# A change to a kernel

A Trainium2 kernel in Tile. Each change is traced through the code before it is run; then its result is given, and at the end why.

## The inputs

From the reference program:

~~~python
D_MODEL = 1024
BATCH = 1
SEQ = 256
DEPTH = 2
HEAD_DIM = 64
NSA_HEADS = 8
NSA_KV_GROUPS = 2
NSA_CMP_BLOCK = 32
NSA_CMP_STRIDE = 16
NSA_CMP_HIDDEN = 128
NSA_SEL_BLOCK = 64
NSA_TOP_N = 16
NSA_WINDOW = 512
MOBA_HEADS = 8
MOBA_BLOCK = 256
MOBA_TOP_K = 3
GLA_HEADS = 4
GLA_DK = D_MODEL // (2 * GLA_HEADS)
GLA_DV = D_MODEL // GLA_HEADS
GLA_GATE_RANK = 16
GLA_TAU = 16.0
GLA_CHUNK = 64
Q_BLOCK = 32
LN_EPS = 1e-5
DEEPNORM_ALPHA = (2.0 * DEPTH) ** 0.25
DEEPNORM_BETA = (8.0 * DEPTH) ** -0.25
NEG = -1e30
FORCE_BONUS = 1e4
NSA_W = NSA_HEADS * HEAD_DIM
NSA_KV_W = NSA_KV_GROUPS * HEAD_DIM
MOBA_W = MOBA_HEADS * HEAD_DIM
MIX_W = NSA_W + MOBA_W
EVEN_SPLITS = (NSA_W, 6 * NSA_KV_W, 3 * NSA_HEADS, NSA_W, MOBA_W, MOBA_W, MOBA_W, MOBA_W)
EVEN_IN = sum(EVEN_SPLITS)
ODD_SPLITS = (GLA_HEADS * GLA_DK, GLA_HEADS * GLA_DK, GLA_HEADS * GLA_DV, GLA_GATE_RANK, GLA_HEADS * GLA_DV)
ODD_IN = sum(ODD_SPLITS)
kernel_name = "nsa_moba_gla_deepnorm_hybrid"
def setup_inputs(seed: int = 0) -> dict:
    key = jax.random.key(seed)
    ks = jax.random.split(key, 16)
    NE = (DEPTH + 1) // 2
    NO = DEPTH // 2
    f32 = jnp.float32
    def nrm(k, shape, scale):
        return jax.random.normal(k, shape, f32) * scale
    L, hd, HID = NSA_CMP_BLOCK, HEAD_DIM, NSA_CMP_HIDDEN
    return {
        "x": jax.random.normal(ks[0], (BATCH, SEQ, D_MODEL), f32),
        "ev_w_in": nrm(ks[1], (NE, D_MODEL, EVEN_IN), D_MODEL ** -0.5),
        "ev_cmp_pos": nrm(ks[2], (NE, 2, L, hd), 0.02),
        "ev_cmp_w1": nrm(ks[3], (NE, 2, L * hd, HID), (L * hd) ** -0.5),
        "ev_cmp_b1": nrm(ks[4], (NE, 2, HID), 0.01),
        "ev_cmp_w2": nrm(ks[5], (NE, 2, HID, hd), HID ** -0.5),
        "ev_w_out": nrm(ks[6], (NE, MIX_W, D_MODEL), DEEPNORM_BETA * MIX_W ** -0.5),
        "ev_ln_g": 1.0 + nrm(ks[7], (NE, D_MODEL), 0.01),
        "ev_ln_b": nrm(ks[8], (NE, D_MODEL), 0.01),
        "od_w_in": nrm(ks[9], (NO, D_MODEL, ODD_IN), D_MODEL ** -0.5),
        "od_gate_w2": nrm(ks[10], (NO, GLA_GATE_RANK, GLA_HEADS * GLA_DK), GLA_GATE_RANK ** -0.5),
        "od_gate_b": nrm(ks[11], (NO, GLA_HEADS * GLA_DK), 0.1),
        "od_gn_g": 1.0 + nrm(ks[12], (NO, GLA_HEADS * GLA_DV), 0.01),
        "od_w_out": nrm(ks[13], (NO, GLA_HEADS * GLA_DV, D_MODEL), DEEPNORM_BETA * (GLA_HEADS * GLA_DV) ** -0.5),
        "od_ln_g": 1.0 + nrm(ks[14], (NO, D_MODEL), 0.01),
        "od_ln_b": nrm(ks[15], (NO, D_MODEL), 0.01),
    }
def setup_inputs(seed=0):
    import zlib
    import numpy as np
    out = dict(_drawn_inputs(seed))
    spreads = {}
    factors = {'ev_cmp_pos': 31.076,
     'ev_cmp_b1': 60.023,
     'ev_ln_g': 15.048,
     'ev_ln_b': 33.942,
     'od_gate_w2': 2.695,
     'od_gate_b': 6.244,
     'od_gn_g': 200.0,
     'od_ln_g': 189.898,
     'od_ln_b': 189.284}
    for name, (base, spread) in spreads.items():
        noise = np.random.default_rng([zlib.crc32(name.encode()), seed]).standard_normal(out[name].shape)
        drawn = base * np.exp(spread * noise) if base else spread * noise
        out[name] = __import__('jax').numpy.asarray(drawn.astype(out[name].dtype))
    for name, factor in factors.items():
        out[name] = (out[name] * factor).astype(out[name].dtype)
    return out
~~~

## The kernel

This version passes the check below. Parts that the changes do not touch are left out, as marked.

~~~python
from contextlib import ExitStack
import concourse.bass as bass
import concourse.tile as tile
from concourse import mybir
from concourse.masks import make_identity
F32 = mybir.dt.float32
F32R = mybir.dt.float32r
BF16 = mybir.dt.bfloat16
I8 = mybir.dt.int8
AF = mybir.ActivationFunctionType
ALU = mybir.AluOpType
AX = mybir.AxisListType
P = 128
D = 1024
S = 256
KC = D // P
NC = S // P
HD = 64
NH = 8
# ... lines 20 to 29 stand in the diff
BANKS = {'d': 3, 's': 2, 't': 2, 'o': 1}
ALPHA = 4.0 ** 0.25
EPS = 1e-5
TAU = 16.0
GH = 4
DV = 256
BIG = 1e30
def build(tc, I, out):
    nc = tc.nc
    V = nc.vector
    A = nc.scalar
    G = nc.gpsimd
    T = nc.tensor
    ENG = {"V": V, "G": G}
    uid = [0]
    def nm(s):
        uid[0] += 1
        return f"{s}_{uid[0]}"
    with ExitStack() as ctx:
        def pool(name, bufs=1, stack=ctx, **kw):
            return stack.enter_context(tc.tile_pool(name=name, bufs=bufs, **kw))
        cp = pool("cp")
# ... lines 52 to 55 left out
        def bank(tag):
            return ps.tile([P, 512], F32, tag=tag, bufs=BANKS[tag], name=nm(tag))
        def split_psum(hi, lo, src):
            A.copy(hi, src)
            V.tensor_sub(lo, src, hi.bitcast(F32))
        def cols(w, *parts):
            def pieces(half):
                out = []
                off = 0
                for c0, n in parts:
                    out.append((lambda r, o=off, n=n: r[:, :, o:o + n], w[:, 4 * half:4 * half + 4, c0:c0 + n]))
                    off += n
                return out
            return pieces
# ... lines 70 to 73 left out
        def add_w(pieces, n, paired=False, fine=False):
            plan.append((pieces, n, paired, fine))
            return len(plan) - 1
# ... lines 77 to 110 left out
        def weights(i, ahead=2):
            top = min(2 * len(plan), 2 * i + 2 + ahead)
            while len(loaded) < top:
                while len(raws) < min(2 * len(plan), len(loaded) + 5):
                    raws.append(load_w(*divmod(len(raws), 2)))
                loaded.append(split_w(*divmod(len(loaded), 2), raws[len(loaded)]))
            return loaded[2 * i:2 * i + 2]
# ... lines 118 to 120 left out
        def denseB(o, w, i, xt):
            xh, xl = xt
            s = slice(i * P, (i + 1) * P)
            terms = []
            for k in range(KC):
                wh, wl = (t[:, k % KH_, s] for t in w[k // KH_])
                terms += [(wh, xh[:, k]), (wh, xl[:, k]), (wl, xh[:, k])]
            products(o, terms)
        def denseA(o, w, c, xt):
            s = slice(c * P, (c + 1) * P)
            terms = []
            for k in range(KC):
                wh, wl = (t[:, k % KH_] for t in w[k // KH_])
                xh, xl = (t[:, k, s] for t in xt)
                terms += [(xh, wh), (xh, wl), (xl, wh)]
            products(o, terms)
# ... lines 137 to 139 left out
        def transpose_rows(src, c, xt, hs_=(0, 1), tag="t"):
            for h in hs_:
                pt = bank(tag)
# ... lines 143 to 149 left out
        def load_x(q, t, h, n):
            xd = I["x"][0].rearrange("(c p) d -> p c d", p=P)
            for c in range(NC):
                q.dma_start(t[c][:, h * n:(h + 1) * n], xd[:, c, h * n:(h + 1) * n])
        idle = cp.tile([P, 512], BF16, tag="lng", name="idle")
# ... lines 155 to 162 left out
        def new_x():
            return [cp.tile([P, D], F32, tag=f"x{c}", name=nm("x")) for c in range(NC)]
        x = new_x()
        load_x(nc.sync, x, 0, D // 2)
        ident = cp.tile([P, P], F32, name="ident")
# ... lines 168 to 171 left out
        lnb = {}
        def load_ln(which):
            for n in ("g", "b"):
                t = cp.tile([P, D], F32, tag="ln" + n, name=nm("ln" + n))
                nc.sync.dma_start(t, I[f"{which}_ln_{n}"].broadcast_to([P, D]))
                lnb[which, n] = t
        class LayerNorm:
            def __init__(self, xv, c, which):
                self.x, self.c, self.w = xv[c], c, which
                self.st = cp.tile([P, 4, 6], F32, tag="lnst", bufs=2, name=nm("lnst"))
# ... lines 182 to 186 left out
            def finish(self, dst):
# ... lines 188 to 193 left out
                if dst is None:
# ... lines 195 to 198 left out
                    G.tensor_tensor(x[:, sl], x[:, sl], b[:, sl], ALU.add)
                    for sl in qs[:3]:
                        V.scalar_tensor_tensor(x[:, sl], x[:, sl], mv[:, 0:1], g[:, sl], ALU.subtract, ALU.mult)
                        V.scalar_tensor_tensor(x[:, sl], x[:, sl], rs[:, 0:1], b[:, sl], ALU.mult, ALU.add)
                    return
                V.tensor_scalar(rs[:, 1:2], mv[:, 0:1], -1.0, None, ALU.mult)
                for sl in qs[:2]:
                    A.activation(x[:, sl], x[:, sl], AF.Identity, bias=rs[:, 1:2])
                    G.tensor_tensor(x[:, sl], x[:, sl], g[:, sl], ALU.mult)
                for sl in qs[2:]:
                    V.scalar_tensor_tensor(x[:, sl], x[:, sl], mv[:, 0:1], g[:, sl], ALU.subtract, ALU.mult)
                for sl in qs[2:] + qs[:2]:
                    V.scalar_tensor_tensor(x[:, sl], x[:, sl], rs[:, 0:1], b[:, sl], ALU.mult, ALU.add)
                    nc.sync.dma_start(dst[:, self.c, sl], x[:, sl])
        We = I["ev_w_in"][0].rearrange("(k p) n -> p k n", p=P)
        Wo = I["ev_w_out"][0]
        WoN = Wo[0:512].rearrange("(g t d) n -> g d t n", g=2, t=4)
        WoM = Wo[512:1024].rearrange("(k p) n -> p k n", p=P)
# ... lines 217 to 229 stand in the diff
            elif kind == "z":
                i_mix[step] = add_w(cols(We, (3352 + 256 * (j - 2), 256)), 256)
        i_eo = []
        for j in range(4):
            cs = slice(256 * j, 256 * j + 256)
            i_eo.append(add_w(lambda half, cs=cs: [(lambda r: r, WoM[:, :, cs])] if half else
                              [(lambda r, g=g: r[g * HD:(g + 1) * HD], WoN[g][:, :, cs]) for g in range(2)], 256))
        vt = lambda j: add_w(cols(Wd, (1024 + 260 * j, 260)), 260)
        i_gv = {j: vt(j) for j in (3, 0, 1)}
        i_gq, i_gk = [], []
        for j in range(2):
            i_gq.append(add_w(cols(Wd, (256 * j, 256)), 256))
            i_gk.append(add_w(cols(Wd, (512 + 256 * j, 256)), 256))
        i_gv[2] = vt(2)
        i_gz = [add_w(cols(Wd, (2064 + 256 * j, 256)), 256) for j in range(4)]
        i_oo = [add_w(cols(WoO, (256 * j, 256)), 256) for j in range(4)]
        raws.append(load_w(0, 0))
        load_x(nc.sync, x, 1, D // 2)
# ... lines 248 to 255 stand in the diff
        G.iota(distc, pattern=[[P, NC], [-16, 16]], base=-31, channel_multiplier=1,
               allow_small_or_imprecise_dtypes=True)
        ahead = cm.tile([P, S], F32, tag="kT2_1", name="ahead")
        b8 = ep.tile([P, NH, S], BF16, name="b8")
        V.tensor_scalar(ahead, dist, 0.0, 8.0 * BIG, ALU.min, ALU.mult)
        V.scalar_tensor_tensor(dist, dist, -4.0, ahead, ALU.mult, ALU.add)
        for h in range(NH):
            V.tensor_scalar(b8[:, h], dist, 2.0 ** -h, None, ALU.mult)
        aheadc = cm.tile([P, NC, 16], F32, name="aheadc")
        bc8 = ep.tile([P, NC, 4, 2, 16], F32, name="bc8")
        seen = ep.tile([P, NC], F32, name="seen")
        V.tensor_scalar(seen, distc[:, :, 0], 0.0, None, ALU.is_ge)
        V.tensor_scalar(aheadc, distc, 0.0, 8.0 * BIG, ALU.min, ALU.mult)
        V.scalar_tensor_tensor(distc, distc, -4.0, aheadc, ALU.mult, ALU.add)
        for t in range(4):
            for g in range(2):
                G.tensor_scalar(bc8[:, :, t, g, :], distc, 2.0 ** -(4 * g + t), None, ALU.mult)
        xt = new_xt()
        with tc.manual_schedule(engines={nc.tensor.engine, nc.scalar.engine, nc.vector.engine}):
# ... lines 275 to 285 left out
            loaded.append(split_w(0, 0, raws[0]))
            warm(1)
            for c in range(NC):
                if c == 1:
                    first((0, 1), False)
                transpose_rows(x[c], c, xt, (1,), "s")
            loaded.append(split_w(0, 1, raws[1]))
            first((0, 1), True)
            for k in range(2, KC, 2):
                first((k, k + 1), False)
                first((k, k + 1), True)
        halves = (slice(0, HD), slice(HD, P))
        def products2(outs, terms):
            for n, (a, b) in enumerate(terms):
                for g, o in enumerate(outs):
                    T.matmul(o, a[halves[g]], b[halves[g]], start=(n == 0), stop=(n == len(terms) - 1))
        KH = ep.tile([P, 2, S], F32R, name="KH")
        KL = ep.tile([P, 2, S], F32R, name="KL")
# ... lines 304 to 318 stand in the diff
        nc.sync.dma_start(rows[32:34, :], I["ev_cmp_b1"][0])
        nc.sync.dma_start(rows[34:42, :], I["od_gn_g"][0].rearrange("(a p) -> a p", p=P))
# ... lines 321 to 341 stand in the diff
                for r in range(2):
                    A.copy(kT2[r * HD:(r + 1) * HD, g, :], pv[g * HD:(g + 1) * HD, r, :])
            s = cm.tile([P, 16, 2, 16], F32, name=f"st{k}")
            G.memset(s[:, :, :, NCMP:], 0.0)
            pos = cst[:, 16 * k:16 * k + 16]
            for g in range(2):
                for u in range(2):
                    src = kT2[:, g, 8 * u:8 * u + 120].rearrange("p (n m) -> p m n", m=8)
# ... lines 350 to 470 stand in the diff
                    vs = slice(b * P + g * HD, b * P + (g + 1) * HD)
                    T.matmul(po[g * HD:(g + 1) * HD, P:S], Vn[:, 1, vs], pts[g][:, 2, b, :], start=False, stop=False,
                             tile_position=(0, g * HD), skip_group_check=True)
            for b in range(2):
                for g in range(2):
                    vs = slice(b * P + g * HD, b * P + (g + 1) * HD)
# ... lines 477 to 510 stand in the diff
        osb = {}
        def keep_o(k, po):
# ... lines 513 to 549 stand in the diff
        def level_mask(li):
            m = cp.tile([P, P], F32, tag="mask", name=nm("mask"))
            mc = cp.tile([P, 32], F32, tag="maskc", name=nm("maskc"))
            if li == 6:
                V.tensor_reduce(diag, ident.rearrange("p (a n) -> p n a", n=32), AX.X, ALU.add)
                return
            tc.keep_in_program_order(G.memset(m, 1.0))
            if li == 5:
                v = m.rearrange("p (n s) -> p n s", s=32)
                G.affine_select(v, v, [[-32, 4], [0, 32]], ALU.is_ge, 0.0, base=0, channel_multiplier=1)
                G.affine_select(m, m, [[1, P]], ALU.is_gt, 0.0, base=0, channel_multiplier=-1)
                G.affine_select(v, v, [[32, 4], [0, 32]], ALU.is_ge, 0.0, base=31, channel_multiplier=-1)
                V.tensor_reduce(mc, m.rearrange("p (a n) -> p n a", n=32), AX.X, ALU.add)
                V.tensor_copy(upper, mc)
                return
            s = 1 << li
            n = P // (2 * s)
            for q in range(2):
                v = m.rearrange("p (n two s) -> p n two s", two=2, s=s)[:, :, 1 - q, :]
                G.affine_select(v, v, [[-2 * s, n], [0, s]], ALU.is_ge, 0.0, base=-s * q, channel_multiplier=1)
# ... lines 570 to 591 stand in the diff
            pd = bank("d")
            denseA(pd[:, :256], w, c, mt)
            ln.piece(pd[:, :256], slice(256 * j, 256 * j + 256))
        def out_proj(i_w, mt, which, dst, after):
            lns = [LayerNorm(x, c, which) for c in range(NC)]
            ws = []
            for j in range(4):
                ws.append(weights(i_w[j], AHEAD_O[j]))
                out_piece(lns[0], ws[j], j, 0, mt)
                if j == 0:
                    out_piece(lns[1], ws[j], j, 1, mt)
            lns[0].finish(dst)
# ... lines 604 to 606 left out
            lns[1].finish(dst)
            after(1)
        out_proj(i_eo, mx, "ev", None, lambda c: transpose_rows(x[c], c, x1t))
        op = pool("op", reuse_waits="tile")
        ob = pool("ob", 2, reuse_waits="tile")
# ... lines 612 to 619 left out
        gwh = ob.tile([P, 512], F32R, tag="mb", name="gwh")
        gwl = ob.tile([P, 512], F32R, tag="mb", name="gwl")
# ... lines 622 to 626 left out
        def v_tile(j, c, ahead):
            pd = bank("d")
# ... lines 629 to 633 left out
        with tc.high_priority():
            pt = bank("t")
# ... lines 636 to 664 left out
                t = cp.tile([P, D], F32, tag="lng" if i == 1 else "lnb", name=nm("dd"))
# ... lines 666 to 694 left out
        def level(s, dd):
# ... lines 696 to 698 left out
            mb_ = ob.tile([P, GH, P], F32, tag="mb", name=nm("mb"))
# ... lines 700 to 714 left out
            if s <= 16:
                for h in range(GH):
                    for j in range(4):
                        js = slice(32 * j, 32 * j + 32)
                        T.matmul(pa[js, 32 * h:32 * h + 32], ma[:, h, js], mb_[:, h, js], start=True, stop=True,
                                 tile_position=(0, 32 * j))
                li = s.bit_length() - 1
# ... lines 722 to 725 left out
            for h in range(GH):
# ... lines 727 to 729 left out
                for a in (0, 64):
                    rows, other = slice(a, a + 64), (64 - a if s == 64 else a)
                    cols_ = slice(other, other + 64)
                    T.matmul(pv[rows, h, cols_], ma[:, h, rows], mb_[:, h, cols_], start=True, stop=True,
                             tile_position=(0, a))
# ... lines 735 to 745 left out
        for j in range(2):
            for i in range(2):
                pd = bank("d")
                denseB(pd[:, :S], weights(i_gq[j]), i, x1t)
                A.activation(gq[:, 2 * j + i], pd[:, :S], AF.Copy, scale=float(P) ** -0.5)
            for i in range(2):
                pd = bank("d")
# ... lines 753 to 755 left out
        for c in range(NC):
            for h in range(GH):
                for j in range(4):
                    js = slice(32 * j, 32 * j + 32)
                    cs = slice(c * P + 32 * j, c * P + 32 * j + 32)
                    o = (c * GH + h) * 32
                    T.matmul(pa[js, o:o + 32], gk[:, h, cs], gq[:, h, cs], start=True, stop=True,
                             tile_position=(0, 32 * j))
# ... lines 764 to 768 left out
        for i, s in enumerate(steps):
# ... lines 770 to 772 left out
            if s == 32:
                pt = bank("t")
# ... lines 775 to 791 left out
        for c in range(NC):
            po = [bank("o"), bank("s")] if c == 0 else [bank("s"), bank("o")]
            outs = [po[h // 2][:, (h % 2) * DV:(h % 2 + 1) * DV] for h in range(GH)]
            for h, o in enumerate(outs):
                vs = slice(h * DV, (h + 1) * DV)
# ... lines 797 to 808 left out
        for j in range(4):
            js = slice(256 * j, 256 * j + 256)
            for c in range(NC):
                pd = bank("d")
                denseA(pd[:, :256], weights(i_gz[j]), c, x1t)
                th = ob.tile([P, 256], F32, tag="tho", bufs=4, name=nm("tho"))
                A.activation(th, pd[:, :256], AF.Tanh, scale=0.5)
                V.scalar_tensor_tensor(th, th, 1.0, pd[:, :256], ALU.add, ALU.mult)
                V.tensor_tensor(gon[:, c, js], gon[:, c, js], th, ALU.mult)
                pt = bank("t")
                ts_ = slice(c * P, (c + 1) * P)
                ks = (2 * j, 2 * j + 1)
                for i, k in enumerate(ks):
                    T.transpose(pt[:, i * P:(i + 1) * P], gon[:, c, k * P:(k + 1) * P], ident)
                for i, k in enumerate(ks):
                    A.activation(m2t[0][:, k, ts_], pt[:, i * P:(i + 1) * P], AF.Copy, scale=gnh[:, k:k + 1])
                for i, k in enumerate(ks):
                    V.scalar_tensor_tensor(m2t[1][:, k, ts_], pt[:, i * P:(i + 1) * P], gnh[:, k:k + 1],
                                           m2t[0][:, k, ts_].bitcast(F32), ALU.mult, ALU.subtract)
        load_ln("od")
        outd = out[0].rearrange("(c p) d -> p c d", p=P)
        out_proj(i_oo, m2t, "od", outd, lambda c: None)
_INS = ["x", "ev_w_in", "ev_cmp_pos", "ev_cmp_w1", "ev_cmp_b1", "ev_cmp_w2", "ev_w_out", "ev_ln_g", "ev_ln_b",
        "od_w_in", "od_gate_w2", "od_gate_b", "od_gn_g", "od_w_out", "od_ln_g", "od_ln_b"]
def kernel(**inputs):
# ... lines 834 to 840 stand in the diff
        arrays[name] = a
        I[name] = nc.dram_tensor(name, a.shape, mybir.dt.from_np(a.dtype), kind="ExternalInput").ap()
    out = nc.dram_tensor("out", (1, S, D), F32, kind="ExternalOutput").ap()
    with tile.TileContext(nc, schedule_with_timeline_sim=True) as tc:
        build(tc, I, out)
    r = run_bass_kernel_spmd(nc, [arrays], core_ids=[0])
    return r.results[0]["out"]
~~~

## The check

Each version is built for the chip and then run in the instruction-level simulator with its race detector on. The run must end, and the outputs must be finite and agree with the reference within bounds. A version can fail by a data race, a semaphore race, a deadlock, NaN or inf, wrong values, a read of memory that it has not written, or a refusal by the build. The simulator fills memory that was never written with NaN and refuses most reads of bytes that still belong to an earlier tile. Tile gives a tile its slot at its first write; tiles of one tag take their slots in the order in which the code first writes them, while other ready work may be reordered; a deadlock over slots is found when the kernel is built.

## Change 1, to the kernel above

~~~diff
--- before.py
+++ after.py
@@ -20,10 +20,13 @@
 NCMP = 15
 WMAX = 280
 AHEAD_O = (2, 2, 1, 5)
-SEQ = 'n0 v0 k0 n1 q0 v1 p1 p0 n2 k1 q1 z0 n3 p2 p3 z1 z2 z3'
-X_AT = 16
+SEQ = """Q0.0 Q0.1 C0.0 N0a C0.1 N0b V0.0 w V0.1 h N0c Q1.0 N0d g Q1.1 N1a v0.0 s N1b v0.1 t k0.0 N1c k0.1 N1d u N2a
+q0.0 N0e N2b q0.1 N1e M0a v1.0 N2c M1a v1.1 N2d k1.0 M0c N3a k1.1 M1c N2e N3b q1.0 M0e q1.1 M1e M2a z0.0 N3c M3a
+z0.1 N3d z1.0 M2c N3e z1.1 M3c z2.0 M2e z2.1 M3e z3.0 z3.1"""
+W1_AT = "Q0.0"
+LN_AT = "v0.0"
+X_AT = "z3.1"
 MK_BUFS = 2
-TH_OWN = 1
 LO_ON = ("VVVV VVVG VVVG VGGG VGGG VGVV VVVG VVVG VVGG VVVV VVVG VGVG VVVG VVGG VVGG VVVV VVVG VVVG "
          "VGVG VGGG VVVG VVVG VGGG VVGG VGGG VGVV VGVG VVVV VVVG VVVG VVVV VVVG VVVV VVVG VGGG").split()
 LEVEL_ON = "G--G VVVG GVVV GVVG GVGG VVVG GVGG VVVV".split()
@@ -217,13 +220,18 @@
         Wd = I["od_w_in"][0].rearrange("(k p) n -> p k n", p=P)
         WoO = I["od_w_out"][0].rearrange("(k p) n -> p k n", p=P)
         i_k = add_w(cols(We, (768, 128), (1024, 128)), 256, fine=True)
-        i_q = [add_w(cols(We, (128 * j, 128), (256 + 128 * j, 128)), 256, True) for j in range(2)]
-        i_cmp = add_w(cols(We, (512, 256)), 256)
-        i_v = add_w(cols(We, (896, 128), (1152, 152)), 280)
         i_mix = {}
         for step in SEQ.split():
-            kind, j = step[0], int(step[1])
-            if kind in "qkv":
+            if step[-2:] != ".0":
+                continue
+            kind, j, step = step[0], int(step[1]), step[:2]
+            if kind == "Q":
+                i_mix[step] = add_w(cols(We, (128 * j, 128), (256 + 128 * j, 128)), 256, True)
+            elif kind == "C":
+                i_mix[step] = add_w(cols(We, (512, 256)), 256)
+            elif kind == "V":
+                i_mix[step] = add_w(cols(We, (896, 128), (1152, 152)), 280)
+            elif kind in "qkv":
                 i_mix[step] = add_w(cols(We, ({"q": 1816, "k": 2328, "v": 2840}[kind] + 256 * j, 256)), 256)
             elif kind == "z" and j < 2:
                 i_mix[step] = add_w(cols(We, (1304 + 128 * j, 128), (1560 + 128 * j, 128)), 256, True)
@@ -248,8 +256,8 @@
         raws.append(load_w(0, 1))
         ev = ExitStack()
         ep = pool("ep", stack=ev, reuse_waits="tile")
-        cm_stack = ExitStack()
-        cm = pool("cm", stack=cm_stack)
+        cm = pool("cm", stack=ev)
+        eb = pool("eb", 2, stack=ev, reuse_waits="tile")
         dist = cm.tile([P, S], F32, tag="kT2_0", name="dist")
         G.iota(dist, pattern=[[-1, S]], base=P, channel_multiplier=1, allow_small_or_imprecise_dtypes=True)
         distc = cm.tile([P, NC, 16], F32, name="distc")
@@ -304,15 +312,6 @@
         weights(i_k)
         for i, pd in enumerate(pks):
             split_psum(KH[:, i], KL[:, i], pd[:, :S])
-        Q = []
-        for j in range(2):
-            for i in range(2):
-                pd = bank("d")
-                denseB(pd[:, :S], weights(i_q[j]), i, xt)
-                q = [ep.tile([P, S], F32R, name=f"Q{n}{2 * j + i}") for n in "hl"]
-                split_psum(*q, pd[:, :S])
-                Q.append(q)
-        weights(i_cmp)
         rows = cp.tile([42, P], F32, name="rows")
         for k in range(2):
             nc.sync.dma_start(rows[16 * k:16 * k + 16, :], I["ev_cmp_pos"][0, k].rearrange("(m r) d -> m (r d)", r=2))
@@ -321,21 +320,32 @@
         w2 = cm.tile([P, 2, 2, HD], F32, name="w2")
         for k in range(2):
             nc.sync.dma_start(w2[:, :, k, :], I["ev_cmp_w2"][0].rearrange("k h d -> h k d"))
-        w1 = []
+        w1 = {}
         for k in range(2):
-            t = cm.tile([P, 16, P], F32, name=f"w1_{k}")
-            nc.sync.dma_start(t, I["ev_cmp_w1"][0, k].rearrange("(m p) h -> p m h", p=P))
-            w1.append(t)
+            for u in range(2):
+                t = cp.tile([P, 8, P], F32, tag=("x0", "x1", "lng", "lnb")[2 * k + u], name=f"w1_{k}{u}")
+                w1[k, u] = t
+        def load_w1():
+            for (k, u), t in w1.items():
+                nc.sync.dma_start(t, I["ev_cmp_w1"][0, k].rearrange("(m p) h -> p m h", p=P)[:, 8 * u:8 * u + 8])
         cst = cp.tile([P, 42], F32, name="cst")
-        pt = bank("t")
-        T.transpose(pt[:, :42], rows, ident[:42, :42])
-        V.tensor_copy(cst, pt[:, :42])
         b1h = cm.tile([P, 2], F32, name="b1h")
-        V.tensor_scalar(b1h, cst[:, 32:34], 0.5, None, ALU.mult)
+        Q = []
+        def queries(j, i):
+            pd = bank("d")
+            denseB(pd[:, :S], weights(i_mix[f"Q{j}"]), i, xt)
+            q = [ep.tile([P, S], F32R, name=f"Q{n}{2 * j + i}") for n in "hl"]
+            split_psum(*q, pd[:, :S])
+            Q.append(q)
         st = []
-        for k in range(2):
+        def cmp_rows(j, k):
             pd = bank("d")
-            denseB(pd[:, :S], weights(i_cmp), k, xt)
+            denseB(pd[:, :S], weights(i_mix["C0"]), k, xt)
+            if k == 0:
+                pt = bank("t")
+                T.transpose(pt[:, :42], rows, ident[:42, :42])
+                V.tensor_copy(cst, pt[:, :42])
+                V.tensor_scalar(b1h, cst[:, 32:34], 0.5, None, ALU.mult)
             kT2 = cm.tile([P, 2, P], F32, tag=f"kT2_{k}", name=f"kT2_{k}")
             pv = pd[:, :S].rearrange("p (u r) -> p r u", r=2)
             for g in range(2):
@@ -350,121 +360,138 @@
                     V.tensor_tensor(s[:, 8 * u:8 * u + 8, g, :NCMP], src,
                                     pos[:, 8 * u:8 * u + 8, None].to_broadcast([P, 8, NCMP]), ALU.add)
             st.append(s)
-        pc = bank("t")
-        for m in range(16):
+        cmp = {}
+        def cmp_w():
+            pc = bank("t")
+            for m in range(16):
+                for k in range(2):
+                    j = 2 * k + m % 2
+                    T.matmul(pc[32 * j:32 * j + 32, :P], st[k][:, m].rearrange("p g n -> p (g n)"),
+                             w1[k, m // 8][:, m % 8], start=(m < 2), stop=(m >= 14), tile_position=(0, 32 * j))
+            cmp["part"] = part = cm.tile([P, P], F32, name="part")
+            V.tensor_copy(part, pc[:, :P])
+            cmp["fold"] = fold = cm.tile([P, 2, 32], F32, name="fold")
+            iv = ident.rearrange("p (k r n) -> p k r n", k=2, r=2)
+            G.tensor_tensor(fold, iv[:, :, 0, :], iv[:, :, 1, :], ALU.add)
+        def cmp_h():
+            ph = bank("t")
+            T.matmul(ph[:, :64], cmp["part"], cmp["fold"].rearrange("p k n -> p (k n)"), start=True, stop=True)
+            cmp["hid"] = hid = cm.tile([P, 2, 32], F32, name="hid")
+            hth = cm.tile([P, 2, 32], F32, tag="kT2_0", name="hth")
+            hu = cm.tile([P, 2, 32], F32, name="hu")
             for k in range(2):
-                j = 2 * k + m % 2
-                T.matmul(pc[32 * j:32 * j + 32, :P], st[k][:, m].rearrange("p g n -> p (g n)"), w1[k][:, m],
-                         start=(m < 2), stop=(m >= 14), tile_position=(0, 32 * j))
-        part = cm.tile([P, P], F32, name="part")
-        V.tensor_copy(part, pc[:, :P])
-        fold = cm.tile([P, 2, 32], F32, name="fold")
-        iv = ident.rearrange("p (k r n) -> p k r n", k=2, r=2)
-        G.tensor_tensor(fold, iv[:, :, 0, :], iv[:, :, 1, :], ALU.add)
-        ph = bank("t")
-        T.matmul(ph[:, :64], part, fold.rearrange("p k n -> p (k n)"), start=True, stop=True)
-        hid = cm.tile([P, 2, 32], F32, name="hid")
-        hth = cm.tile([P, 2, 32], F32, tag="kT2_0", name="hth")
-        hu = cm.tile([P, 2, 32], F32, name="hu")
-        for k in range(2):
-            A.activation(hth[:, k], ph[:, 32 * k:32 * k + 32], AF.Tanh, bias=b1h[:, k:k + 1], scale=0.5)
-            V.tensor_scalar(hu[:, k], ph[:, 32 * k:32 * k + 32], cst[:, 32 + k:33 + k], None, ALU.add)
-        V.scalar_tensor_tensor(hid, hth, 1.0, hu, ALU.add, ALU.mult)
-        pk = bank("t")
-        T.matmul(pk[:, :32], w2[:, 0].rearrange("p a d -> p (a d)"), hid[:, 0], start=True, stop=True)
-        kcf = ep.tile([P, 2, 16], F32, name="kcf")
-        G.memset(kcf, 0.0)
-        for g in range(2):
-            V.tensor_scalar(kcf[halves[g], g], pk[halves[g], 16 * g:16 * g + 16], 0.5, None, ALU.mult)
-        mb = cm.tile([P, NH], F32, name="mb")
-        V.tensor_reduce(mb, ident.rearrange("p (a n) -> p a n", n=16), AX.X, ALU.add)
-        V.tensor_scalar(mb, mb, 0.5, None, ALU.mult)
-        hrep = cm.tile([P, 4, 32], F32, name="hrep")
-        V.tensor_copy(hrep, hid[:, 1:2, :].to_broadcast([P, 4, 32]))
-        pvv = bank("t")
-        T.matmul(pvv[:, :HD], hrep.rearrange("p a n -> p (a n)"), w2[:, 1, 0], start=True, stop=True)
-        vblk = ep.tile([P, NH, HD], F32, name="vblk")
-        V.tensor_tensor(vblk, pvv[:, None, :HD].to_broadcast([P, NH, HD]), mb[:, :, None].to_broadcast([P, NH, HD]),
-                        ALU.mult)
-        cm_stack.close()
-        eb = pool("eb", 2, stack=ev, reuse_waits="tile")
+                A.activation(hth[:, k], ph[:, 32 * k:32 * k + 32], AF.Tanh, bias=b1h[:, k:k + 1], scale=0.5)
+                V.tensor_scalar(hu[:, k], ph[:, 32 * k:32 * k + 32], cst[:, 32 + k:33 + k], None, ALU.add)
+            V.scalar_tensor_tensor(hid, hth, 1.0, hu, ALU.add, ALU.mult)
+            cmp["hrep"] = hrep = cm.tile([P, 4, 32], F32, name="hrep")
+            V.tensor_copy(hrep, hid[:, 1:2, :].to_broadcast([P, 4, 32]))
+        def cmp_g():
+            pk = bank("t")
+            T.matmul(pk[:, :32], w2[:, 0].rearrange("p a d -> p (a d)"), cmp["hid"][:, 0], start=True, stop=True)
+            kcf = cmp["kcf"] = ep.tile([P, 2, 16], F32, name="kcf")
+            G.memset(kcf, 0.0)
+            for g in range(2):
+                V.tensor_scalar(kcf[halves[g], g], pk[halves[g], 16 * g:16 * g + 16], 0.5, None, ALU.mult)
+            mb = cm.tile([P, NH], F32, name="mb")
+            V.tensor_reduce(mb, ident.rearrange("p (a n) -> p a n", n=16), AX.X, ALU.add)
+            V.tensor_scalar(mb, mb, 0.5, None, ALU.mult)
+            pvv = bank("t")
+            T.matmul(pvv[:, :HD], cmp["hrep"].rearrange("p a n -> p (a n)"), w2[:, 1, 0], start=True, stop=True)
+            vblk = cmp["vblk"] = ep.tile([P, NH, HD], F32, name="vblk")
+            V.tensor_tensor(vblk, pvv[:, None, :HD].to_broadcast([P, NH, HD]),
+                            mb[:, :, None].to_broadcast([P, NH, HD]), ALU.mult)
         Vn = ep.tile([P, NC, 256], F32, name="Vn")
         sig = ep.tile([P, NC, NH, 3], F32, name="sig")
-        for c in range(NC):
+        def values(j, c):
             pd = bank("d")
-            denseA(pd[:, :280], weights(i_v), c, xt)
+            denseA(pd[:, :280], weights(i_mix["V0"]), c, xt)
             V.tensor_copy(Vn[:, c], pd[:, :256])
             A.activation(sig[:, c], pd[:, 256:280].rearrange("p (h b) -> p h b", b=3), AF.Exp, scale=-1.0)
-        V.tensor_scalar(sig, sig, 1.0, None, ALU.add)
-        V.reciprocal(sig, sig)
-        psT = bank("t")
-        for n in range(2):
-            for t in range(4):
-                T.matmul(psT[32 * t:32 * t + 32, :S], kcf.rearrange("p g n -> p (g n)"),
-                         Q[t][n].bitcast(F32), start=(n == 0), stop=(n == 1), tile_position=(0, 32 * t))
-        scT = eb.tile([P, S], F32, tag="ng", name="scT")
-        A.copy(scT, psT[:, :S])
-        pss = bank("s")
-        for c in range(NC):
-            T.transpose(pss[:, c * P:(c + 1) * P], scT[:, c * P:(c + 1) * P], ident)
-        pcT = ep.tile([P, NC, P], F32, name="pcT")
-        sc = ep.tile([P, 16, 16], F32, name="sc")
-        V.tensor_tensor(sc, pss[:, :256].rearrange("p (a n) -> p a n", n=16),
-                        bc8.rearrange("p c t g n -> p (c t g) n"), ALU.add)
-        scm = ep.tile([P, 16], F32, name="scm")
-        V.tensor_reduce(scm, sc, AX.X, ALU.max)
-        V.tensor_tensor(sc, sc, scm[:, :, None].to_broadcast([P, 16, 16]), ALU.subtract)
-        A.activation(sc, sc, AF.Exp, scale=0.125)
-        scl = ep.tile([P, 16], F32, name="scl")
-        V.tensor_reduce(scl, sc, AX.X, ALU.add)
-        V.reciprocal(scl, scl)
-        for c in range(NC):
-            V.scalar_tensor_tensor(scl[:, 8 * c:8 * c + 8].rearrange("p (t g) -> p t g", g=2),
-                                   scl[:, 8 * c:8 * c + 8].rearrange("p (t g) -> p t g", g=2), seen[:, c:c + 1],
-                                   sig[:, c].rearrange("p (g t) b -> p t g b", g=2)[:, :, :, 0], ALU.mult, ALU.mult)
-        V.tensor_tensor(sc, sc, scl[:, :, None].to_broadcast([P, 16, 16]), ALU.mult)
-        pt = bank("t")
-        for c in range(NC):
-            T.transpose(pt[:, c * P:(c + 1) * P], sc[:, 8 * c:8 * c + 8, :].rearrange("p a n -> p (a n)"), ident)
-        V.tensor_copy(pcT, pt[:, :256].rearrange("p (c q) -> p c q", c=2))
-        def exps(pS, c, h, sm):
-            nb, w = pS.shape[1], P * (c + 1)
-            ng = eb.tile([P, 2, S], F32, tag="ng", name=nm("ng"))
-            pr = eb.tile([P, 2, S], F32, tag="pr", bufs=3, name=nm("pr"))
-            for b in range(nb):
-                V.tensor_tensor_reduce(ng[:, b, :w], pS[:, b], b8[:, h, S - w:], -0.125, 3e38, ALU.add, ALU.min,
-                                       sm[:, 0, b:b + 1])
-                A.activation(pr[:, b, :w], ng[:, b, :w], AF.Exp, bias=sm[:, 0, b:b + 1], scale=-1.0,
-                             accum_out=sm[:, 1, b:b + 1])
-            return pr
-        def sums():
-            return eb.tile([P, 2, 3, 2], F32, tag="sm", bufs=4, name=nm("sm"))
-        def nsa_pair(t):
-            pts = [eb.tile([P, 3, 2, P], F32, tag="PT", bufs=3, name=nm("PT")) for g in range(2)]
+            if c == 1:
+                V.tensor_scalar(sig, sig, 1.0, None, ALU.add)
+                V.reciprocal(sig, sig)
+        def cmp_s():
+            psT = bank("t")
+            for n in range(2):
+                for t in range(4):
+                    T.matmul(psT[32 * t:32 * t + 32, :S], cmp["kcf"].rearrange("p g n -> p (g n)"),
+                             Q[t][n].bitcast(F32), start=(n == 0), stop=(n == 1), tile_position=(0, 32 * t))
+            cmp["scT"] = scT = eb.tile([P, S], F32, tag="ng", bufs=4, name="scT")
+            A.copy(scT, psT[:, :S])
+        def cmp_t():
+            pss = bank("t")
             for c in range(NC):
-                w = P * (c + 1)
-                pS = [bank("s")[:, :2 * w].rearrange("p (b k) -> p b k", b=2) for g in range(2)]
-                qh, ql = (q[:, c * P:(c + 1) * P] for q in Q[t])
-                kh, kl = (k[:, :, :w] for k in (KH, KL))
-                products2(pS, [(qh, kh), (ql, kh), (qh, kl)])
-                sm = sums()
-                prs = [exps(pS[g], c, 4 * g + t, sm[:, g]) for g in range(2)]
-                V.reciprocal(sm[:, :, 2], sm[:, :, 1])
-                V.tensor_tensor(sm[:, :, 2], sm[:, :, 2], sig[:, c].rearrange("p (g t) b -> p t g b", g=2)[:, t, :, 1:3],
-                                ALU.mult)
-                for g, pr in enumerate(prs):
+                T.transpose(pss[:, c * P:(c + 1) * P], cmp["scT"][:, c * P:(c + 1) * P], ident)
+            sc = cmp["sc"] = ep.tile([P, 16, 16], F32, name="sc")
+            V.tensor_tensor(sc, pss[:, :256].rearrange("p (a n) -> p a n", n=16),
+                            bc8.rearrange("p c t g n -> p (c t g) n"), ALU.add)
+            scm = ep.tile([P, 16], F32, name="scm")
+            V.tensor_reduce(scm, sc, AX.X, ALU.max)
+            V.tensor_tensor(sc, sc, scm[:, :, None].to_broadcast([P, 16, 16]), ALU.subtract)
+            A.activation(sc, sc, AF.Exp, scale=0.125)
+            scl = ep.tile([P, 16], F32, name="scl")
+            V.tensor_reduce(scl, sc, AX.X, ALU.add)
+            V.reciprocal(scl, scl)
+            for c in range(NC):
+                cs = scl[:, 8 * c:8 * c + 8].rearrange("p (t g) -> p t g", g=2)
+                V.scalar_tensor_tensor(cs, cs, seen[:, c:c + 1],
+                                       sig[:, c].rearrange("p (g t) b -> p t g b", g=2)[:, :, :, 0], ALU.mult, ALU.mult)
+            V.tensor_tensor(sc, sc, scl[:, :, None].to_broadcast([P, 16, 16]), ALU.mult)
+        def cmp_u():
+            pt = bank("t")
+            for c in range(NC):
+                T.transpose(pt[:, c * P:(c + 1) * P], cmp["sc"][:, 8 * c:8 * c + 8, :].rearrange("p a n -> p (a n)"),
+                            ident)
+            pcT = cmp["pcT"] = ep.tile([P, NC, P], F32, name="pcT")
+            V.tensor_copy(pcT, pt[:, :256].rearrange("p (c q) -> p c q", c=2))
+        def exps(pS, pr, h, sm):
+            w = pS.shape[1]
+            ng = eb.tile([P, S], F32, tag="ng", bufs=4, name=nm("ng"))
+            V.tensor_tensor_reduce(ng[:, :w], pS, b8[:, h, S - w:], -0.125, 3e38, ALU.add, ALU.min, sm[:, 0:1])
+            A.activation(pr, ng[:, :w], AF.Exp, bias=sm[:, 0:1], scale=-1.0, accum_out=sm[:, 1:2])
+        def new_pr():
+            return eb.tile([P, 2, S], F32, tag="pr", bufs=6, name=nm("pr"))
+        def new_sm():
+            return eb.tile([P, 2, 2, 3], F32, tag="sm", bufs=8, name=nm("sm"))
+        pairs = {}
+        def nsa_scores(t, c):
+            w = P * (c + 1)
+            pS = [bank("s")[:, :2 * w].rearrange("p (b k) -> p b k", b=2) for g in range(2)]
+            qh, ql = (q[:, c * P:(c + 1) * P] for q in Q[t])
+            kh, kl = (k[:, :, :w] for k in (KH, KL))
+            products2(pS, [(qh, kh), (ql, kh), (qh, kl)])
+            sm = new_sm()
+            prs = [new_pr() for g in range(2)]
+            for g in range(2):
+                for b in range(2):
+                    exps(pS[g][:, b], prs[g][:, b, :w], 4 * g + t, sm[:, g, b])
+            V.reciprocal(sm[:, :, :, 2], sm[:, :, :, 1])
+            V.tensor_tensor(sm[:, :, :, 2], sm[:, :, :, 2],
+                            sig[:, c].rearrange("p (g t) b -> p t g b", g=2)[:, t, :, 1:3], ALU.mult)
+            for g in range(2):
+                for b in range(2):
+                    V.tensor_scalar(prs[g][:, b, :w], prs[g][:, b, :w], sm[:, g, b, 2:3], None, ALU.mult)
+            pairs["n", t, c] = prs
+        def new_pt():
+            return [eb.tile([P, 3, 2, P], F32, tag="PT", bufs=4, name=nm("PT")) for g in range(2)]
+        def nsa_transposes(t, c):
+            if ("N", t) not in pairs:
+                pairs["N", t] = new_pt()
+            for g, pr in enumerate(pairs["n", t, c]):
+                pt = bank("t")
+                for kc in range(c + 1):
                     for b in range(2):
-                        V.tensor_scalar(pr[:, b, :w], pr[:, b, :w], sm[:, g, 2, b:b + 1], None, ALU.mult)
-                    pt = bank("t")
-                    for kc in range(c + 1):
-                        for b in range(2):
-                            o = (2 * kc + b) * P
-                            T.transpose(pt[:, o:o + P], pr[:, b, kc * P:(kc + 1) * P], ident)
-                    dst = pts[g][:, 0] if c == 0 else pts[g][:, 1:3].rearrange("p a b q -> p (a b) q")
-                    A.copy(dst, pt[:, :2 * w].rearrange("p (a q) -> p a q", q=P))
+                        o = (2 * kc + b) * P
+                        T.transpose(pt[:, o:o + P], pr[:, b, kc * P:(kc + 1) * P], ident)
+                PT = pairs["N", t][g]
+                dst = PT[:, 0] if c == 0 else PT[:, 1:3].rearrange("p a b q -> p (a b) q")
+                A.copy(dst, pt[:, :2 * P * (c + 1)].rearrange("p (a q) -> p a q", q=P))
+        def nsa_outputs(t):
+            pts = pairs["N", t]
             po = bank("o")
             for g in range(2):
-                T.matmul(po[g * HD:(g + 1) * HD, :S], vblk[:, 2 * t + g, :], pcT.rearrange("p c q -> p (c q)"),
+                T.matmul(po[g * HD:(g + 1) * HD, :S], cmp["vblk"][:, 2 * t + g, :],
+                         cmp["pcT"].rearrange("p c q -> p (c q)"),
                          start=True, stop=False, tile_position=(0, g * HD), skip_group_check=True)
             for b in range(2):
                 for g in range(2):
@@ -477,34 +504,42 @@
                     T.matmul(po[g * HD:(g + 1) * HD, :S], Vn[:, 0, vs], pts[g][:, 0:2, b, :], start=False,
                              stop=(b == 1), tile_position=(0, g * HD), skip_group_check=True)
             keep_o(t, po)
-        def moba_pair(t):
-            pts = []
+        def moba_scores(t):
             pS = [bank("s") for g in range(2)]
-            for c in range(NC):
+            for c in reversed(range(NC)):
                 o, w = P * c, P * (c + 1)
                 qh, ql = (q[:, c * P:(c + 1) * P] for q in mQ[t])
                 kh, kl = (k[:, :w] for k in mK[t])
                 products2([p[:, o:o + w] for p in pS], [(qh, kh), (ql, kh), (qh, kl)])
-            sm = [sums() for c in range(NC)]
+            sm = new_sm()
+            prs = [new_pr() for g in range(2)]
             for g in range(2):
-                PT = eb.tile([P, 3, 2, P], F32, tag="PT", bufs=3, name=nm("PTm"))[:, :, 0, :]
+                for c in range(NC):
+                    o, w = P * c, P * (c + 1)
+                    exps(pS[g][:, o:o + w], prs[g][:, c, :w], 2 * t + g, sm[:, g, c])
+            V.reciprocal(sm[:, :, :, 2], sm[:, :, :, 1])
+            for g in range(2):
+                for c in range(NC):
+                    w = P * (c + 1)
+                    V.tensor_scalar(prs[g][:, c, :w], prs[g][:, c, :w], sm[:, g, c, 2:3], None, ALU.mult)
+            pairs["m", t] = prs
+        def moba_transposes(t):
+            pairs["M", t] = new_pt()
+            for g, pr in enumerate(pairs["m", t]):
                 pt = bank("t")
                 for c in range(NC):
-                    w = P * (c + 1)
-                    pr = exps(pS[g][:, P * c:P * c + w].rearrange("p (b k) -> p b k", b=1), c, 2 * t + g, sm[c][:, g])
-                    V.reciprocal(sm[c][:, g, 2, :1], sm[c][:, g, 1, :1])
-                    V.tensor_scalar(pr[:, 0, :w], pr[:, 0, :w], sm[c][:, g, 2, :1], None, ALU.mult)
                     for kc in range(c + 1):
                         o = (c + kc) * P
-                        T.transpose(pt[:, o:o + P], pr[:, 0, kc * P:(kc + 1) * P], ident)
-                A.copy(PT, pt[:, :3 * P].rearrange("p (a q) -> p a q", q=P))
-                pts.append(PT)
+                        T.transpose(pt[:, o:o + P], pr[:, c, kc * P:(kc + 1) * P], ident)
+                A.copy(pairs["M", t][g][:, :, 0, :], pt[:, :3 * P].rearrange("p (a q) -> p a q", q=P))
+        def moba_outputs(t):
             po = bank("o")
             for c in range(NC):
                 for kc in range(c + 1):
                     for g in range(2):
                         vs = slice((2 * t + g) * HD, (2 * t + g + 1) * HD)
-                        T.matmul(po[g * HD:(g + 1) * HD, c * P:(c + 1) * P], Vm[:, kc, vs], pts[g][:, c + kc, :],
+                        T.matmul(po[g * HD:(g + 1) * HD, c * P:(c + 1) * P], Vm[0][:, kc, vs],
+                                 pairs["M", t][g][:, c + kc, 0, :],
                                  start=(kc == 0), stop=(kc == c), tile_position=(0, g * HD), skip_group_check=True)
             keep_o(4 + t, po)
         mx = new_xt()
@@ -513,37 +548,38 @@
             t = ep.tile([P, S], F32, tag="osb", bufs=8, name=nm("osb"))
             A.activation(t, po[:, :S], AF.Copy, scale=0.5)
             osb[k] = t
-        def gate(k, w, i):
+        def gate(j, i):
+            k = 2 * j + i
             pd = bank("d")
-            denseB(pd[:, :S], w, i, xt)
+            denseB(pd[:, :S], weights(i_mix[f"z{j}"]), i, xt)
             pz = pd[:, :S]
-            th = eb.tile([P, S], F32, tag="th" if TH_OWN else "mk0", bufs=TH_OWN or MK_BUFS, name=nm("th"))
-            g2 = eb.tile([P, S], F32, tag="g2" if TH_OWN else "mk1", bufs=TH_OWN or MK_BUFS, name=nm("g2"))
+            th = eb.tile([P, S], F32, tag="th", bufs=1, name=nm("th"))
+            g2 = eb.tile([P, S], F32, tag="g2", bufs=1, name=nm("g2"))
             A.activation(th, pz, AF.Tanh, scale=0.5)
             V.scalar_tensor_tensor(g2, th, 1.0, pz, ALU.add, ALU.mult)
             V.tensor_tensor(g2, g2, osb[k], ALU.mult)
             A.copy(mx[0][:, k, :], g2)
             V.tensor_sub(mx[1][:, k, :], g2, mx[0][:, k, :].bitcast(F32))
-        Vm = cp.tile([P, NC, D // 2], F32, tag="x0", name="Vm")
         mQ, mK = {}, {}
-        def moba_q(j):
-            q = cp.tile([P, 2, 2, S], F32R, tag="x1", name=nm("mq"))
-            for i in range(2):
-                pd = bank("d")
-                denseB(pd[:, :S], weights(i_mix[f"q{j}"]), i, xt)
-                mQ[2 * j + i] = [q[:, i, n] for n in range(2)]
-                split_psum(*mQ[2 * j + i], pd[:, :S])
-        def moba_k(j):
-            for i in range(2):
-                pd = bank("d")
-                denseB(pd[:, :S], weights(i_mix[f"k{j}"]), i, xt)
-                mK[2 * j + i] = [eb.tile([P, S], F32R, tag=f"mk{n}", bufs=MK_BUFS, name=nm("mk")) for n in range(2)]
-                split_psum(*mK[2 * j + i], pd[:, :S])
-        def moba_v(j):
-            for c in range(NC):
-                pd = bank("d")
-                denseA(pd[:, :256], weights(i_mix[f"v{j}"]), c, xt)
-                V.tensor_copy(Vm[:, c, 256 * j:256 * j + 256], pd[:, :256])
+        def moba_q(j, i):
+            if i == 0:
+                mQ["tile"] = cp.tile([P, 2, 2, S], F32R, tag="x1", name=nm("mq"))
+            pd = bank("d")
+            denseB(pd[:, :S], weights(i_mix[f"q{j}"]), i, xt)
+            mQ[2 * j + i] = [mQ["tile"][:, i, n] for n in range(2)]
+            split_psum(*mQ[2 * j + i], pd[:, :S])
+        def moba_k(j, i):
+            pd = bank("d")
+            denseB(pd[:, :S], weights(i_mix[f"k{j}"]), i, xt)
+            mK[2 * j + i] = [eb.tile([P, S], F32R, tag=f"mk{n}", bufs=MK_BUFS, name=nm("mk")) for n in range(2)]
+            split_psum(*mK[2 * j + i], pd[:, :S])
+        Vm = []
+        def moba_v(j, c):
+            if not Vm:
+                Vm.append(cp.tile([P, NC, D // 2], F32, tag="x0", name="Vm"))
+            pd = bank("d")
+            denseA(pd[:, :256], weights(i_mix[f"v{j}"]), c, xt)
+            V.tensor_copy(Vm[0][:, c, 256 * j:256 * j + 256], pd[:, :256])
         lvm = cp.tile([P, 5, 32], I8, name="lvm")
         upper = cp.tile([P, 32], I8, name="upper")
         diag = cp.tile([P, 32], F32, name="diag")
@@ -570,22 +606,31 @@
                 G.affine_select(v, v, [[2 * s, n], [0, s]], ALU.is_ge, 0.0, base=s - 1 + s * q, channel_multiplier=-1)
             V.tensor_reduce(mc, m.rearrange("p (a n) -> p n a", n=32), AX.X, ALU.add)
             V.tensor_copy(lvm[:, li], mc)
-        def gates(j):
-            for i in range(2):
-                gate(2 * j + i, weights(i_mix[f"z{j}"]), i)
-        does = {"n": nsa_pair, "p": moba_pair, "q": moba_q, "k": moba_k, "v": moba_v, "z": gates}
+        dense = {"Q": queries, "C": cmp_rows, "V": values, "q": moba_q, "k": moba_k, "v": moba_v, "z": gate}
+        stages = {"Na": lambda t: nsa_scores(t, 1), "Nb": lambda t: nsa_scores(t, 0),
+                  "Nc": lambda t: nsa_transposes(t, 1), "Nd": lambda t: nsa_transposes(t, 0), "Ne": nsa_outputs,
+                  "Ma": moba_scores, "Mc": moba_transposes, "Me": moba_outputs}
+        alone = {"w": cmp_w, "h": cmp_h, "g": cmp_g, "s": cmp_s, "t": cmp_t, "u": cmp_u}
         masks = iter(range(7))
-        for n, step in enumerate(SEQ.split()):
-            does[step[0]](int(step[1]))
-            if step[0] in "qkvz":
-                for li in masks:
-                    level_mask(li)
-                    break
-            if n == 1:
-                load_ln("ev")
-            if n == X_AT:
-                x = new_x()
-                load_x(A, x, 0, D)
+        with tc.manual_schedule(engines={nc.tensor.engine}):
+            for step in SEQ.split():
+                if "." in step:
+                    dense[step[0]](int(step[1]), int(step[3]))
+                    if step[0] in "qkz" and step[3] == "1":
+                        for li in masks:
+                            level_mask(li)
+                            break
+                elif len(step) == 3:
+                    stages[step[0] + step[2]](int(step[1]))
+                else:
+                    alone[step]()
+                if step == W1_AT:
+                    load_w1()
+                if step == LN_AT:
+                    load_ln("ev")
+                if step == X_AT:
+                    x = new_x()
+                    load_x(A, x, 0, D)
         ev.close()
         x1t = new_xt()
         def out_piece(ln, w, j, c, mt):
@@ -834,7 +879,7 @@
     import numpy as np
     import concourse.bacc as bacc
     from concourse.bass_utils import run_bass_kernel_spmd
-    nc = bacc.Bacc("TRN2", target_bir_lowering=False, num_devices=1)
+    nc = bacc.Bacc("TRN2", target_bir_lowering=False, num_devices=1, dynamic_dma_scratch_size=1024)
     arrays, I = {}, {}
     for name in _INS:
         a = np.ascontiguousarray(inputs[name])
~~~

### Trace

1. Hunks in the diff's order.
- Constants: `SEQ` becomes a list of half steps; `W1_AT`, `LN_AT`, `X_AT` become names; `TH_OWN` goes.
- Weight plan: Q, C, V join `i_mix`, built from the steps ending in `.0`.
- Pools: `cm` moves to the `ev` stack, `eb` opens early.
- Query loop removed; it returns as `queries(j, i)`.
- `w1` becomes four `cp` tiles [P, 8, P] on tags x0, x1, lng, lnb, loaded by `load_w1`.
- The compression chain becomes `cmp_rows`, `cmp_w`, `cmp_h`, `cmp_g`, `cmp_s`, `cmp_t`, `cmp_u`. `values` writes Vn and sig.
- NSA and MoBA pairs become scores, transposes and outputs. Tags: pr 6, sm 8, PT 4, ng 4.
- Gates and MoBA projections take half steps; Vm is made on first use.
- A driver loop runs under `manual_schedule` for the tensor engine only.
- The DMA scratch is set to 1024.

2. Weight order. The `.0` steps come as Q0, C0, V0, Q1, v0, k0, q0, v1, k1, q1, z0, z1, z2, z3, after `i_k`: 15 entries. The old plan had 5 + 10 = 15. With 20 later entries that is 35, and `LO_ON` holds 18 + 17 = 35 strings. Every `.1` step comes before the next `.0` step, so `loaded[2 * i:2 * i + 2]` is called in plan order. The widths of these 15 stay 256 and 280, with `WMAX = 280`. The plan agrees with its uses.

3. Names. The keys "Q0", "C0", "V0" match `i_mix[f"Q{j}"]`, `i_mix["C0"]` and `i_mix["V0"]`. A step such as `N0a` has length 3 and goes to `stages["Na"](0)`; `w`, `h`, `g`, `s`, `t`, `u` go to `alone`. No key is missing.

4. First trips of the driver. `Q0.0` and `Q0.1` append Q[0] and Q[1]. `load_w1` runs after `Q0.0`: tags x0 and x1 held x, whose transposes are traced earlier. `C0.0` transposes rows, writes cst and b1h, then st[0]. Does `pos` read cst before it is written? `V.tensor_copy(cst, pt[:, :42])` stands before the additions in the same call, so that is ordered.

5. Fourth trip: `N0a` calls `nsa_scores(0, 1)`. Its operands in turn: Q[0] exists; KH and KL were written after `weights(i_k)`; b8 was written in the loop over NH. The scores go to two s banks, `exps` writes sm columns 0 and 1, and `V.reciprocal(sm[:, :, :, 2], sm[:, :, :, 1])` writes column 2. Then comes `V.tensor_tensor(sm[:, :, :, 2], sm[:, :, :, 2], sig[:, c]...[:, t, :, 1:3], ALU.mult)` with c = 1. Who has written `sig[:, 1]`?

6. Writers of sig. `sig = ep.tile(...)` writes nothing. The writers are `A.activation(sig[:, c], ...)` in `values(0, c)`, and the add and reciprocal under `if c == 1`. They are reached by `V0.0` and `V0.1`. `SEQ` starts `Q0.0 Q0.1 C0.0 N0a C0.1 N0b V0.0 w V0.1`, so N0a is traced fourth, N0b sixth, V0.0 seventh and V0.1 ninth. Before the change the loop over c with `denseA(pd[:, :280], weights(i_v), c, xt)` and both corrections ran before any `nsa_pair`. That order is now lost.

7. Can the scheduler repair this? Dependencies come from the traced history of accesses. A read traced before the write becomes something the write must wait for, not a producer of the read. `manual_schedule` fixes only the tensor engine's order, and freedom on Vector cannot turn the later write into the earlier read's source. The tile has not had its first write at N0a, so it has no slot and no bytes of its own. N0b repeats the fault with `sig[:, 0]`. Finding: both chunks of t = 0 take their branch gates from a tile never written. The value would be NaN or another tile's bytes, and it is refused as a read before that becomes an output. The seam may also show in the scheduler as a reader without a slot.

8. Other users of sig. N1a stands after Q1.1, which is after V0.1. `t` reads sig column 0 of the branch axis, later still. Only N0a and N0b are early.

9. Compression chain. `w` comes after C0.1, so st has both entries, and `w1[k, m // 8][:, m % 8]` for m = 0, 7, 8, 15 gives halves 0, 0, 1, 1 and indices 0, 7, 0, 7. The DMA slices `8 * u:8 * u + 8` agree. `h` reads part and fold, `g` reads hid and hrep, `s` needs Q[0..3] and follows Q1.1. `u` precedes N0e. Every link has its producer ahead.

10. One-slot tags in `cp`. x0 carries x, w1_00, Vm, x; Vm is first written at v0.0, after `w`. x1 carries x, w1_01, mq, mq, x; the second mq is at q1.0, after M0a and M1a. lng and lnb carry w1 halves until `w`, then the load after v0.0. The last x is loaded at z3.1, after M3e, the last reader of Vm. These orders hold.

11. PT with 4 slots. At M1c the N2 and M0 tiles fill all four, and N2e stands after M1c. Is that a deadlock? M1c's tensor instructions write only t banks, and the PT write is `A.copy`, so the tensor queue reaches N2e and frees two slots. The t banks wait only on M0c's copies. No cycle here. For pr, N2a, N2b and M0a hold six, N2c frees two before M1a, and M0c follows N2d. mk at k1.0 needs M0a, which comes earlier.

12. osb and masks. z0.0 follows N0e, z0.1 follows N1e, z1.0 follows N2e, z1.1 follows N3e, z2.1 follows M1e, z3.0 follows M2e and z3.1 follows M3e. The mask steps are k0, q0, k1, q1, z0..z3, eight for seven masks.

13. MoBA scores share one bank: c = 1 in columns 128:384 completes its group before c = 0 starts in 0:128. A clear of the written-bits leaves the data, as the Trainium skill's PSUM page states, so nothing is lost. The space total cannot be formed, since several pools' lines are left out.

14. Forecast. One fault is certain on every schedule: `nsa_scores(0, 1)` and `nsa_scores(0, 0)` read sig before `values` gives it any byte. Nothing else found comes before it. The expected report is a read of unwritten memory; a scheduler stuck on the slotless tile, or NaN, are less likely faces of the same fault.

Verdict before the run: it reads memory that it has not written, or goes out of bounds (chance of passing: 4 in 100).

### Result

The version read memory that it had not written, or went out of bounds.

~~~text
RuntimeError: Attempt to read data for sbuf tensor sig_287 (id: 47) accessed memory that's uninitialized
~~~

## Trying a fix

Steps 5 to 7 of the trace found this: the unwritten tensor `sig_287` is the tile `sig`, which N0a and N0b multiply into `sm` before V0.0 and V0.1. The repair places both score steps after V0.1, whose `if c == 1` branch corrects both chunks.

~~~diff
--- before.py
+++ after.py
@@ -21,5 +21,5 @@
 WMAX = 280
 AHEAD_O = (2, 2, 1, 5)
-SEQ = """Q0.0 Q0.1 C0.0 N0a C0.1 N0b V0.0 w V0.1 h N0c Q1.0 N0d g Q1.1 N1a v0.0 s N1b v0.1 t k0.0 N1c k0.1 N1d u N2a
+SEQ = """Q0.0 Q0.1 C0.0 C0.1 V0.0 w V0.1 N0a h N0b Q1.0 N0c g N0d Q1.1 N1a v0.0 s N1b v0.1 t k0.0 N1c k0.1 N1d u N2a
 q0.0 N0e N2b q0.1 N1e M0a v1.0 N2c M1a v1.1 N2d k1.0 M0c N3a k1.1 M1c N2e N3b q1.0 M0e q1.1 M1e M2a z0.0 N3c M3a
 z0.1 N3d z1.0 M2c N3e z1.1 M3c z2.0 M2e z2.1 M3e z3.0 z3.1"""
~~~

V0.1 now precedes N0a, so both chunks of `sig` are written and corrected first. The `.0` order is unchanged, so the weight plan and `LO_ON` still fit. N0a, N0b and N1a fill six `pr` slots, and N0c frees two before N1b. No tile is added. The remaining risk is a fault hidden behind the first: wrong values, a race, or a slot wait involving left-out lines. The traced producers favour a pass. Chance of passing: 83 in 100.

The patched version passed the check.

The run confirms that every read of `sig` now follows its writers in the simulator; the patched version was not run on a chip. The fault is cured with more order than needed: only the multiply by `sig` needs V0.1, yet the score matmuls and `exps` of N0a and N0b now stand behind V0.1 as well, which gives up part of the interleaving. N0c also moves behind Q1.0. The multiply could instead be split out of `nsa_scores`. The other moves in the line were not tested alone.

## Why change 1 failed

The deciding rule is the check's: most reads of memory never written are refused, and the multiply by `sig` in `nsa_scores` is such a read. Tile takes dependencies from the traced accesses, so a read traced before its writer gets no producer, and the later write must wait for it.

In the first kernel the `for c in range(NC)` loop and the two corrections were traced before any `nsa_pair`.

A chip would be harmed too (not run): by the code the gates would multiply the probabilities by leftover bytes.

The trace in hindsight. The forecast was right. Steps 5 and 6 decided it, and both hold: the reader at the fourth step, the writers at the seventh and ninth. Recounted: 15 weight entries before and after, 20 later ones, and 18 + 17 = 35 strings in `LO_ON`; eight mask steps for seven masks. Step 7 left open whether the scheduler would stick on a tile without a slot; the message settles that, since the build finished and the simulator reported the read. The patched version keeps the pool tags, the slot counts and the order of the `.0` steps, but moves N0a, N0b, N0c and N0d among the early steps. Its pass bears out the closures of steps 9 to 13 for that order in the simulator. The space total that step 13 could not form rested on left-out lines; the pass shows that the build found room. The trace named no second fault, and none showed.

To carry over. When a list of steps replaces straight-line code in Tile, trace each read of a side operand, here the gates in `sig`, after every write whose value it needs. For `sig` that is not only the first write but also the corrections under `if c == 1` in V0.1.
